# A change to a kernel

A Trainium2 kernel in raw Bass. Each change is traced through the code before it is run; then its result is given, and at the end why.

## The inputs

From the reference program:

~~~python
D_MODEL = 1024
BATCH = 1
SEQ = 256
DEPTH = 2
GRID_W = 64
CTX_LEN = 256
N_MIXERS = 2
N_POOL_LAYERS = (DEPTH + 1) // 2
N_DELTA_LAYERS = DEPTH // 2
NORM_EPS = 1e-6
POOL_WINDOWS = (2, 4, 8, 16)
N_POOL_GROUPS = 4
POOL_GROUP = D_MODEL // N_POOL_GROUPS
DN_HEADS = 8
DN_HEAD_DIM = D_MODEL // DN_HEADS
DN_CONV = 5
DN_CHUNK = 64
PEER_HEADS = 8
PEER_KEY_DIM = 256
PEER_N_KEYS = 128
PEER_N_EXPERTS = PEER_N_KEYS ** 2
PEER_TOPK = 16
PEER_BLOCK = 128
kernel_name = "hybrid_pool_deltanet_peer_dit"
_drawn_inputs = setup_inputs
def setup_inputs(seed: int = 0) -> dict:
    key = jax.random.key(seed)
    ks = jax.random.split(key, 24)
    D = D_MODEL
    f32 = jnp.float32
    nrm = lambda k, shape, s: jax.random.normal(k, shape, f32) * s
    dt = jnp.exp(jax.random.uniform(ks[13], (N_DELTA_LAYERS, 2, DN_HEADS), f32,
                                    minval=float(np.log(1e-3)), maxval=float(np.log(1e-1))))
    return {
        "x": nrm(ks[0], (BATCH, SEQ, D), 1.0),
        "c": nrm(ks[1], (BATCH, D), 1.0),
        "ctx": nrm(ks[2], (BATCH, CTX_LEN, D), 1.0),
        "c_ctx": nrm(ks[3], (D,), 1.0),
        "mod_w": nrm(ks[4], (DEPTH, D, 6 * D), 0.5 * D ** -0.5),
        "mod_b": nrm(ks[5], (DEPTH, 6 * D), 0.02),
        "norm1_g": 1.0 + nrm(ks[6], (DEPTH, D), 0.02),
        "norm2_g": 1.0 + nrm(ks[7], (DEPTH, D), 0.02),
        "pool_w": nrm(ks[8], (N_POOL_LAYERS, N_POOL_GROUPS, POOL_GROUP, POOL_GROUP), POOL_GROUP ** -0.5),
        "pool_scale": 1.0 + nrm(ks[9], (N_POOL_LAYERS, D), 0.1),
        "dn_w_in": nrm(ks[10], (N_DELTA_LAYERS, D, 4 * D + 4 * DN_HEADS), D ** -0.5),
        "dn_conv_w": nrm(ks[11], (N_DELTA_LAYERS, DN_CONV, 3 * D), DN_CONV ** -0.5),
        "dn_a_log": jnp.log(jax.random.uniform(ks[12], (N_DELTA_LAYERS, 2, DN_HEADS), f32, minval=1.0, maxval=16.0)),
        "dn_dt_bias": dt + jnp.log(-jnp.expm1(-dt)),
        "dn_norm_g": 1.0 + nrm(ks[14], (N_DELTA_LAYERS, DN_HEAD_DIM), 0.02),
        "dn_w_out": nrm(ks[15], (N_DELTA_LAYERS, D, D), D ** -0.5),
        "peer_wq": nrm(ks[16], (DEPTH, D, PEER_HEADS * PEER_KEY_DIM), D ** -0.5),
        "peer_keys": nrm(ks[17], (DEPTH, PEER_HEADS, 2, PEER_N_KEYS, PEER_KEY_DIM // 2), (PEER_KEY_DIM // 2) ** -0.5),
        "peer_u": nrm(ks[18], (DEPTH, PEER_N_EXPERTS, D), D ** -0.5),
        "peer_v": nrm(ks[19], (DEPTH, PEER_N_EXPERTS, D), 0.5),
        "final_g": 1.0 + nrm(ks[20], (D,), 0.02),
    }
def setup_inputs(seed=0):
    import zlib
    import numpy as np
    out = dict(_drawn_inputs(seed))
    spreads = {}
    factors = {'ctx': 3.055,
     'c_ctx': 4.378,
     'norm1_g': 4.146,
     'norm2_g': 3.287,
     'dn_norm_g': 8.0,
     'final_g': 2.952}
    for name, (base, spread) in spreads.items():
        noise = np.random.default_rng([zlib.crc32(name.encode()), seed]).standard_normal(out[name].shape)
        drawn = base * np.exp(spread * noise) if base else spread * noise
        out[name] = __import__('jax').numpy.asarray(drawn.astype(out[name].dtype))
    for name, factor in factors.items():
        out[name] = (out[name] * factor).astype(out[name].dtype)
    return out
~~~

## The kernel

This version passes the check below. Parts that the changes do not touch are left out, as marked.

~~~python
from contextlib import ExitStack
import numpy as np
import concourse.bass as bass
import concourse.mybir as mybir
F32 = mybir.dt.float32
F32R = mybir.dt.float32r
BF16 = mybir.dt.bfloat16
U32 = mybir.dt.uint32
I32 = mybir.dt.int32
ACT = mybir.ActivationFunctionType
ALU = mybir.AluOpType
AX = mybir.AxisListType
P = 128
D = 1024
NC = D // P
T = 256
# ... lines 17 to 21 left out
HEADS = 8
# ... lines 23 to 42 left out
AHEAD = 2
# ... lines 44 to 55 left out
def build(nc, a, out):
    ctx = ExitStack()
    with ctx:
        def sb(name, shape, dt=F32):
            return ctx.enter_context(nc.sbuf_tensor(name, shape, dt))
        def sem(name):
            return ctx.enter_context(nc.semaphore(name))
# ... lines 63 to 136 left out
        CH = P // 2
        NV = 2 * HEADS
# ... lines 139 to 141 left out
        BE = at(21504, NV, CH)
        EE = at(22528, NV, 2, CH)
        X = at(24576, NV, CH)
        UM = at(25600, 2, HEADS, P)
        WT = at(27648, 2, 2, HEADS, CH)
        KG = at(29696, 2, HEADS, P)
        DA = at(31744, NV, CH)
        DC = X
        AE = {2: [g4[d].rearrange("p (a b) -> p a b", a=HEADS) for d in range(2)],
              3: [DA[:, HEADS * d:HEADS * d + HEADS, :] for d in range(2)]}
        QG = {2: at(12288, 2, 2, HEADS, CH), 3: at(6144, 2, 2, HEADS, CH)}
        bt = at(20480, 2, HEADS)
        ident_b = at(20640, CH).bitcast(BF16)
        amask_b = at(20704, 2 * P).bitcast(BF16)[:, 0:4 * CH].rearrange("p (a b) -> p a b", a=4)
# ... lines 156 to 164 left out
        o_stats = EE.rearrange("p v a i -> p (v a i)")[:, 0:5 * 2 * HEADS].rearrange("p (k s h) -> p k s h", k=5, s=2)
# ... lines 166 to 168 left out
        C_EYE, C_STRICT, C_INCL, C_E0, C_LEV = 0, 1, 3, 5, 7
        def full_mask(i):
            return masks[:, P * i:P * (i + 1)]
        def chunk_mask(i, n=1):
            o = 5 * P + CH * i
            return masks[:, o:o + CH * n].rearrange("p (a b) -> p a b", a=n)
        BODIES = [(b // 2, (b % 2, 1 - b % 2)) for b in range(4)]
        GROUPS = [(0, 0), (1, 0), (0, 1), (1, 1)]
        def slot_of(b, st):
            return (b + st) % 2
        def slot_tokens(s, i):
            t0 = P * s if i == 0 else P * (1 - s) + CH
            return slice(t0, t0 + CH)
        def half(st, d):
            cc = st if d == 0 else 1 - st
            return cc, slice(CH * cc, CH * cc + CH)
        keys = region(80, (NQ, NKEYS))
        rt = region(108, (1024,))
        top_idx = region(105, (16, 3 * TOPK))
        top = [region(104, (16, TOPK))] + [top_idx[:, :, q * TOPK:(q + 1) * TOPK] for q in (2, 0, 1)]
        qT = region(96, (NQ, T))
        ytok = region(8, (NT, D))
        sq_c = region(16, (NC, T))
        hn_c = region(24, (NC, T))
        nrm_c = region(32, (NC, T))
        inv_c = region(40, (T,))
        std_c = region(41, (T,))
        h_ctx = region(24, (NC, T))
        sc = region(112, (2 * HEADS, 2, NKEYS))
        pY = ctx.enter_context(nc.psum_tensor("pY", [P, 4, 512], F32))
        pS_pair = ctx.enter_context(nc.psum_tensor("pS", [P, 2, 512], F32))
        pG_pair = ctx.enter_context(nc.psum_tensor("pG", [P, 2, 512], F32))
        pS = [pS_pair[:, i] for i in range(2)]
        pG = [pG_pair[:, i] for i in range(2)]
# ... lines 203 to 208 stand in the diff
        hi_ready = sem("hi_ready")
        lo_ready = sem("lo_ready")
        block_done = sem("block_done")
        evacuated = sem("evacuated")
        consts_in = sem("consts_in")
        cvec_in = sem("cvec_in")
        ident_in = sem("ident_in")
        c_hi = sem("c_hi")
        c_lo = sem("c_lo")
        mod_hi = sem("mod_hi")
        mod_lo = sem("mod_lo")
        tokens_in = [sem("ctx_tokens_in"), sem("x_tokens_in")]
        pool_w_in = sem("pool_w_in")
        window_in = [sem("ctx_window_in"), sem("x_window_in")]
        c_spilled = sem("c_spilled")
        chunks_ready = sem("chunks_ready")
        x_chunks = sem("x_chunks")
        x_hat = sem("x_hat")
        z_mm = sem("z_mm")
        z_sb = sem("z_sb")
        ready = sem("ready")
        silu_done = sem("silu_done")
        mod_in = [sem(f"mod_in{i}") for i in range(MOD_RING)]
        mod_done = sem("mod_done")
        row_ready = sem("row_ready")
        mods_T = sem("mods_T")
        mod_ready = sem("mod_ready")
        c_major_ready = sem("c_major_ready")
        c_row_out = sem("c_row_out")
        c_rows_in = sem("c_rows_in")
        mod_tile_in = sem("mod_tile_in")
# ... lines 240 to 300 left out
        def span_at(n):
            i = n if n < N_SPAN else n - N_SPAN
            return i // BITS, 2 * (i % QUAD) + i % BITS // QUAD
        def mod_slot(j):
            if j < RING:
                return raw[j][:, :, :].rearrange("p c e -> p (c e)").rearrange("p (c e) -> p c e", c=2)
            return region(44 + 4 * j, (2, GRP))
        U_PICKS = NE - RING - N_SPAN - N_HALF
        U_ROUTE = RING * 2 * HEADS
        NEG = -3.0e38
        consts2_in = sem("consts2_in")
        c_in = sem("c_in")
        ab_mm = sem("ab_mm")
        tap_first = sem("tap_first")
        silu_c = sem("silu_c")
        l2_sq = sem("l2_sq")
        l2_mm = sem("l2_mm")
        gl_x = sem("gl_x")
        gl_e = sem("gl_e")
        gl_done = sem("gl_done")
        logs_in = sem("logs_in")
        beta_in = sem("beta_in")
        tabs_built = sem("tabs_built")
        small_mm = sem("small_mm")
        trans_mm = sem("trans_mm")
        kt_sb = sem("kt_sb")
        vt_sb = sem("vt_sb")
        kk_mm = sem("kk_mm")
        tabs = sem("tabs")
        ex_ready = sem("ex_ready")
        diag = sem("diag")
        arg_mm = sem("arg_mm")
# ... lines 333 to 339 stand in the diff
        arg2_mm = sem("arg2_mm")
        ae1 = sem("ae1")
        ae2 = sem("ae2")
        att = sem("att")
        qb_mm = sem("qb_mm")
        er = sem("er")
        qg = sem("qg")
        kg = sem("kg")
        rp = sem("rp")
        x_ready = sem("x_ready")
        e_mm = sem("e_mm")
        e_sb = sem("e_sb")
        ew = sem("ew")
        w_mm = sem("w_mm")
        wt_sb = sem("wt_sb")
        u_mm = sem("u_mm")
        u_sb = sem("u_sb")
        ws_mm = sem("ws_mm")
        vn = sem("vn")
        ds_mm = sem("ds_mm")
        s_upd = sem("s_upd")
        o_done = sem("o_done")
        q_sq_in = sem("q_sq_in")
        o_sq = sem("o_sq")
        q_mm = sem("q_mm")
        o_added = sem("o_added")
        o_var_in = sem("o_var_in")
        o_std = sem("o_std")
        o_scaled = sem("o_scaled")
        o_T = sem("o_T")
        o_norm = sem("o_norm")
        y_res = sem("y_res")
        block = ctx.enter_context(nc.Block())
        KD = 2 * L0
        NKV = 2 * HEADS
        K2 = KD + NKV + NIN + NC
        E2 = 2 * (NQ + NE)
        E3 = E2 + NKV + NIN + NC
        class Chain:
            def __init__(self, eng, s):
                self.eng, self.s, self.n, self.base = eng, s, 0, None
            def loop(self, i, per):
                self.base, self.i, self.per, self.start = self.n, i, per, self.n
            def end(self, trips):
                assert self.n - self.base == self.per, (self.n - self.base, self.per)
                self.n, self.base = self.base + self.per * trips, None
            def link(self, ins):
                self.mark(ins)
                self.wait()
            def mark(self, ins):
                self.n += 1
                ins.then_inc(self.s, 1)
            def wait(self):
                self.eng.wait_ge(self.s, self.n if self.base is None else self.i * self.per + self.n)
        @block.sync
        def _(sp):
            sp.dma_start(c_vec, a["cT"]).then_inc(cvec_in, 16)
            def adaln_weights(n0, n1):
                for c in range(MOD_RING * n0, MOD_RING * n1):
                    if n0:
                        sp.wait_ge(mod_lo, c - MOD_RING + 1)
                    sp.dma_start(mod_slot(c % MOD_RING), a["mod_wT"][c]).then_inc(mod_in[c % MOD_RING], 16)
            sp.dma_start(ident[:, :], a["ident"]).then_inc(ident_in, 16)
            adaln_weights(0, 1)
            for dst, src in ((small[:, 0:DEPTH * NMOD], a["mod_bT"]),
                             (small[:, 96:96 + 2 * DEPTH * NC], a["gainT"]),
                             (pool_scale, a["pool_scaleT"])):
                sp.dma_start(dst, src).then_inc(consts_in, 16)
            sp.dma_start(res[1], a["ctxT"]).then_inc(tokens_in[0], 16)
            adaln_weights(1, 2)
            sp.dma_start(pool_w, a["pool_wT"]).then_inc(pool_w_in, 16)
            sp.dma_start(window[:, 8:16, :], a["window"][:, 8:16, :]).then_inc(window_in[0], 16)
# ... lines 412 to 452 left out
            stream(KD, W_IN + HEADS, NKV)
            stream(KD + NKV, W_IN, NIN)
            stream(KD + NKV + NIN, W_OUT, NC)
# ... lines 456 to 461 left out
        def _(act):
# ... lines 463 to 475 left out
            def norm_root(k):
# ... lines 477 to 479 left out
                s.activation(norm_std[k] if k < 4 else std_c if k == 4 else std, pG[1 if k < 3 else 0][:, 0:T], ACT.Sqrt,
                             bias=eps[:, :]).then_inc(std_ready, 1)
            def split_hi(n, k0, j):
# ... lines 483 to 487 left out
                s.copy(hi[slot][:, :, :], raw[slot][:, :, :]).then_inc(hi_ready, 1)
            def h_high(src, q):
                s.copy(h_hi[:, 4 * q:4 * q + 4, :], src[:, 4 * q:4 * q + 4, :]).then_inc(h_hi_ready, 1)
            def peer(g, k0, e0, last, after=None):
                preload(ACT.Gelu)
                def q_blocks(b0, nb):
                    with act.Fori(0, nb // RING) as n:
                        for j in range(RING):
                            split_hi(n, k0 + b0, j + AHEAD)
                            act.wait_ge(block_done, RING * n + (k0 + b0 + j + 1 + RING))
                            s.copy(qT[:, bass.ds(RING * n + (b0 + j), 1), :], pS[j % 2][:, 0:T].unsqueeze(1)).then_inc(evacuated, 1)
# ... lines 499 to 510 left out
                def u_blocks(b0, nb):
                    with act.Fori(0, nb // RING) as n:
                        for j in range(RING):
                            split_hi(n, k0 + NQ + b0, j + AHEAD)
                            act.wait_ge(block_done, RING * n + (k0 + NQ + b0 + j + 1 + RING))
                            s.activation(buf[:, bass.ds(RING * n + (b0 + j), 1), :], pS[j % 2][:, 0:T].unsqueeze(1), ACT.Gelu).then_inc(evacuated, 1)
                act.wait_ge(spilled, (32, 48, 64)[g])
                u_blocks(0, U_ROUTE)
                for j in range(RING):
# ... lines 520 to 525 left out
                    s.activation(buf[:, U_ROUTE + j, :], pY[:, j, 0:T], ACT.Gelu).then_inc(evacuated, 1)
# ... lines 527 to 536 left out
                def u_gelu(b):
                    act.wait_ge(block_done, k0 + NQ + b + 1 + RING)
                    s.activation(buf[:, b, :], pS[b % 2][:, 0:T], ACT.Gelu).then_inc(evacuated, 1)
# ... lines 540 to 557 left out
                def v_body(n, b0, peel):
                    for j in range(RING):
                        b = RING * n + (b0 + j) if n is not None else b0 + j
                        act.wait_ge(block_done, b + (kv + 1))
                        s.copy(w_h(j), buf[:, bass.ds(b, 1), :] if n is not None else buf[:, b:b + 1, :]).then_inc(w_hi, 1)
# ... lines 563 to 573 left out
                s.copy(ytok[:, 0, :], pY[:, 0:2, :].rearrange("p a b -> p (a b)")).then_inc(y_tok, 1)
# ... lines 575 to 581 left out
            def mod_parts(*groups):
                for c in (RING * m + j for m in groups for j in range(RING)):
# ... lines 584 to 586 left out
                    s.copy(hi[c % RING][:, :, :].rearrange("p c e -> p (c e)"), mod_slot(c % MOD_RING).rearrange("p c e -> p (c e)")).then_inc(mod_hi, 1)
            def mod_rows(*groups):
                for m in groups:
                    act.wait_ge(mod_done, m * RING + RING + MOD_RING)
                    s.copy(row[m % 2], pS[m % 2][0:4, :]).then_inc(row_ready, 1)
            def to_sbuf(k, *groups):
                for w in groups:
                    act.wait_ge(z_mm, 4 * k + w + 1)
                    s.copy(z_tok[1 - k][:, w].rearrange("p r c -> p (r c)"), pY[:, w, :]).then_inc(z_sb, 1)
            act.wait_ge(silu_done, 1)
            cs = small[:, 128:128 + 2 * NC].rearrange("p (c b) -> p c b", b=2)
            s.copy(c_parts[:, :, 0:2], cs).then_inc(c_hi, 1)
# ... lines 599 to 632 left out
            for f in range(2):
                to_sbuf(1, 2 * f, 2 * f + 1)
                act.wait_ge(chunks_ready, 4 + 2 * f + 2)
                s.copy(h_hi[:, 4 * f:4 * f + 4, :], nrm[:, 4 * f:4 * f + 4, :]).then_inc(h_hi_ready, 1)
# ... lines 637 to 639 left out
            def conv_blocks(k0, e0, w0, dst, nb, after=(None, None)):
# ... lines 641 to 647 left out
                def gate(n, i):
                    act.wait_ge(evacuated, RING * n + (2 + e0 + RING * i + RING))
# ... lines 650 to 661 left out
            KZ, EZ = KD + NKV + 3 * HEADS, E2 + NKV + 3 * HEADS
            def early_z(j):
                act.wait_ge(block_done, KZ + j + 1 + RING)
                s.copy(zs[:, j:j + 1, :], pS[j % 2][:, 0:T].unsqueeze(1)).then_inc(evacuated, 1)
            act.wait_ge(consts2_in, 16 * 7)
            conv_blocks(KD, E2, HEADS, conv_c, NKV,
                        (lambda: norm(5, res[0], lambda: act.wait_ge(fin_ready, 2)), lambda: norm_root(5)))
            act.wait_ge(silu_c, NKV // RING)
# ... lines 670 to 679 left out
            conv_blocks(KD + NKV, E2 + NKV, 0, conv_x, 3 * HEADS, (decay_logs, lambda: None))
            s.activation(k_sq[1], conv_x[:, HEADS:2 * HEADS], ACT.Square).then_inc(l2_sq, 1)
            for j in range(AHEAD):
                split_hi(None, KZ, j + AHEAD)
                early_z(j)
            act.wait_ge(l2_mm, 1)
            act.wait_ge(gl_done, 1)
            s.activation(logs, pG[1][:, P:P + 32].rearrange("p (a h) -> p a h", a=4), ACT.Ln, bias=eps[:, :], scale=float(D)).then_inc(logs_in, 1)
            preload(ACT.Exp)
            act.wait_ge(tabs_built, 1)
            s.activation(beta, lb_b, ACT.Exp).then_inc(beta_in, 1)
            def prepare(b, ph):
                if b % 2 == 0:
                    if b:
                        act.wait_ge(kg, b)
                    for t in range(2):
                        for f in range(2):
                            act.wait_ge(trans_mm, 2 * (b + t) + f + 1)
                            s.copy(KT[:, t, 4 * f:4 * f + 4], pY[:, f, :].rearrange("p (h i) -> p h i", i=P)).then_inc(kt_sb, 1)
                act.wait_ge(tabs, b + 1)
                s.activation(ex[:, b % 2], tab[:, b % 2], ACT.Exp).then_inc(ex_ready, 1)
                act.wait_ge(be1, b + 1)
                for d in range(2):
                    x = BE[:, HEADS * d:HEADS * d + HEADS, :]
                    s.activation(x, x, ACT.Exp).then_inc(be2, 1)
                if ph:
                    act.wait_ge(ae1, b - 1)
                    for d in range(2):
                        s.activation(AE[b][d], AE[b][d], ACT.Exp).then_inc(ae2, 1)
                    act.wait_ge(qb_mm, 2 * (b - 2) + 1)
                    s.activation(QG[b][:, 0], pY[:, 0:2, :].rearrange("p c (h i) -> p c h i", i=CH), ACT.Exp).then_inc(er, 1)
# ... lines 711 to 719 stand in the diff
            def levels(b):
                for lv in range(4):
# ... lines 722 to 728 stand in the diff
                    act.wait_ge(w_mm, 2 * b + q + 1)
                    for cc in range(2):
                        i = s.copy(WT[:, cc, :, 4 * q:4 * q + 4, :], pY[:, 2 * q + cc, :].rearrange("p (d h i) -> p d h i", d=2, h=4))
                    i.then_inc(wt_sb, 1)
            for b, (ph, tiles) in enumerate(BODIES):
                prepare(b, ph)
                levels(b)
            act.wait_ge(u_mm, 8)
            s.activation(q_sq, conv_x[:, 0:HEADS], ACT.Square).then_inc(q_sq_in, 1)
            preload(ACT.Silu)
            s.activation(zs[:, 0:RING], zs[:, 0:RING], ACT.Silu)
            kz = NKV + 3 * HEADS + RING
            def o_square(st, q):
                act.wait_ge(o_added, 2 * st + q + 1)
                s_ = slot_of(3, st)
                s.activation(o_sqs[:, s_, 4 * q:4 * q + 4], o_tok[:, s_, 4 * q:4 * q + 4], ACT.Square).then_inc(o_sq, 1)
            def o_roots(st, q):
                act.wait_ge(o_var_in, 2 * st + q + 1)
                s_ = slot_of(3, st)
                s.activation(o_root[:, s_, 4 * q:4 * q + 4], o_var[:, s_, 4 * q:4 * q + 4], ACT.Sqrt, bias=eps_q[:, :], scale=float(NC)).then_inc(o_std, 1)
            for j in range(RING):
                split_hi(None, KD + kz, j + AHEAD)
                act.wait_ge(block_done, KD + kz + j + 1 + RING)
                s.activation(zs[:, RING + j:RING + j + 1, :], pY[:, 3, 0:T].unsqueeze(1), ACT.Silu).then_inc(evacuated, 1)
                if j == 1:
                    act.wait_ge(kg, 4)
                    o_square(0, 0)
                    o_square(0, 1)
            preload(ACT.Sqrt)
            o_roots(0, 0)
            o_roots(0, 1)
# ... lines 760 to 762 left out
            for f in range(2):
                act.wait_ge(o_norm, f + 1)
                s.copy(h_hi[:, 4 * f:4 * f + 4, :], o_ch[:, 4 * f:4 * f + 4, :]).then_inc(h_hi_ready, 1)
            def square(c0, c1):
                s.activation(sq[:, c0:c1, :], res[0][:, c0:c1, :], ACT.Square).then_inc(squares, 1)
            for j in range(NC):
                split_hi(None, KD + NKV + NIN, j + AHEAD)
# ... lines 770 to 786 left out
        def _(ve):
# ... lines 788 to 801 left out
            def front_mods(k, s0, s1):
                ve.wait_ge(mods_T, 8 * s1)
                mods_add(0, s0 * NC, s1 * NC, pG[0][:, 16 * s0:16 * s1])
# ... lines 805 to 817 left out
            def norm_x(part):
# ... lines 819 to 821 left out
                elif part == 1:
# ... lines 823 to 829 left out
            def norm_ctx(part):
# ... lines 831 to 833 left out
                elif part == 1:
# ... lines 835 to 853 left out
            def y_moved(c):
                return (pS, pG)[c // 4][c // 2 % 2][:, (c % 2) * T:(c % 2) * T + T]
# ... lines 856 to 905 left out
            def route_unit(u, n, part):
# ... lines 907 to 920 left out
                elif part == 1:
# ... lines 922 to 927 left out
                elif part == 2:
# ... lines 929 to 944 left out
            def peer(g, k0, e0, last):
# ... lines 946 to 978 left out
                for i, st in enumerate(steps):
# ... lines 980 to 997 left out
                def gate_columns():
# ... lines 999 to 1001 left out
                    v.tensor_copy(pick_pairs[:, :, 0:OCTET], pairs(octets(pG[0][:, 0:T])))
                    v.tensor_copy(pick_pairs[:, :, OCTET:], pairs(octets(pG[0][:, T:2 * T])[:, :, QUAD:]))
                    link(v.tensor_copy(part3_pairs, pairs(octets(pG[1][:, 0:T])[:, :, QUAD:])))
# ... lines 1005 to 1041 left out
                ve.wait_ge(evacuated, 2 + e0 + NQ + NE)
# ... lines 1043 to 1096 left out
            def post_steps():
# ... lines 1098 to 1119 left out
                def gather(which, tile, hs, part):
# ... lines 1121 to 1124 left out
                    def f(g):
# ... lines 1126 to 1128 left out
                        elif part == 1:
                            link(v.tensor_tensor(hotm, hot, lst.unsqueeze(2).to_broadcast([P, HEADS // 2, TOPK, TOPK]), ALU.mult))
                        else:
                            link(v.tensor_reduce(dst.rearrange("p (h k) -> p h k", h=HEADS // 2), hotm, AX.X, ALU.add))
                    return f
                def softmax_out(g):
                    ve.wait_ge(exp_done, g + 1)
                    link(v.tensor_reduce(g16, val, AX.X, ALU.add))
# ... lines 1137 to 1172 left out
            def conv_section(c0, w0, dst, nb):
                with ve.Fori(0, nb // RING) as n:
                    ch.loop(n, RING * 3)
                    for j in range(RING):
# ... lines 1177 to 1184 left out
                        ins.then_inc(evacuated, 1)
# ... lines 1186 to 1192 left out
            conv_section(2 * RING, HEADS + 2 * RING, conv_c[:, 2 * RING:], NKV - 2 * RING)
# ... lines 1194 to 1196 left out
            link(v.tensor_tensor(glog, pG[1][:, 0:P].rearrange("p (a b) -> p a b", a=4), rows(0), ALU.mult))
# ... lines 1198 to 1202 left out
            link(v.tensor_copy(amask_b, chunk_mask(C_STRICT, 4)))
            conv_section(NKV, 0, conv_x[:, 0:2 * RING], 2 * RING)
# ... lines 1205 to 1216 left out
            v.memset(state[1], 0.0).then_inc(s_upd, 1)
            conv_section(NKV + 2 * RING, 2 * RING, conv_x[:, 2 * RING:], 3 * HEADS - 2 * RING)
# ... lines 1219 to 1227 left out
            eye = chunk_mask(C_EYE)
            def spread_rows(dst, col, signal):
                for d in range(2):
                    i = v.tensor_tensor(dst[:, HEADS * d:HEADS * d + HEADS, :], eye.to_broadcast([P, HEADS, CH]),
                                        col[:, d].unsqueeze(2).to_broadcast([P, HEADS, CH]), ALU.mult)
                i.then_inc(signal, 1)
            def of_dir(x, d):
                return x[:, HEADS * d:HEADS * d + HEADS, :]
# ... lines 1236 to 1240 left out
            def scan_update(b, st, q):
# ... lines 1242 to 1246 left out
                for d in range(2):
                    cc, _ = half(st, d)
                    for hh in range(4):
                        h = 4 * q + hh
                        i = v.scalar_tensor_tensor(state[d][:, h, :], state[d][:, h, :], ex[:, b % 2, d, 2 + cc, h:h + 1],
                                                   pG[d][:, P * hh:P * hh + P], ALU.mult, ALU.add)
                i.then_inc(s_upd, 1)
# ... lines 1254 to 1260 left out
            def output_stats(st, q):
# ... lines 1262 to 1264 left out
                link(v.tensor_reduce(o_sum[:, s_, c], o_sqs[:, s_, c], AX.X, ALU.add))
# ... lines 1266 to 1273 left out
            def output_gated(st, q):
# ... lines 1275 to 1278 left out
                for i in range(2):
                    tok = slot_tokens(s_, i)
                    ins = v.scalar_tensor_tensor(o_ch[:, c, tok], y[:, :, CH * i:CH * i + CH], out_g[:, 0:1], zs[:, c, tok], ALU.mult, ALU.mult)
# ... lines 1282 to 1285 left out
            def prepare(b, ph):
                scan = b > 0
                sm = (pY[:, 0, 0:64] if b else pG[0][:, 0:64]).rearrange("p (d k h) -> p d k h", d=2, k=4)
# ... lines 1289 to 1300 left out
                if ph:
# ... lines 1302 to 1305 left out
                    ve.wait_ge(arg_mm, b)
                spread_rows(DA, tb[:, :, 0], diag)
                if scan:
                    scan_vn(b - 1, 0, 0)
                    scan_vn(b - 1, 0, 1)
                if b % 2 == 0:
                    for t in range(2):
                        for f in range(2):
                            ve.wait_ge(trans_mm, 2 * (b + t) + f + 1)
                            v.tensor_copy(VT[:, t, 4 * f:4 * f + 4], pY[:, 2 + f, :].rearrange("p (h i) -> p h i", i=P)).then_inc(vt_sb, 1)
                if scan:
                    scan_update(b - 1, 0, 0)
                ve.wait_ge(arg_mm, b + 1)
                if b:
                    ve.wait_ge(u_mm, 2 * b)
                for d in range(2):
                    i = v.tensor_tensor(of_dir(BE, d), by_head(pY[:, d]), bt[:, d].unsqueeze(2).to_broadcast([P, HEADS, CH]), ALU.subtract)
                i.then_inc(be1, 1)
                if b in (1, 2):
                    scan_update(b - 1, 0, 1)
                if b == 2:
                    scan_vn(1, 1, 0)
                ve.wait_ge(kk_mm, b + 1)
                for d in range(2):
                    ve.wait_ge(be2, 2 * b + d + 1)
                    i = v.scalar_tensor_tensor(of_dir(BE, d), by_head(pY[:, 2 + d]), -1.0, of_dir(BE, d), ALU.mult, ALU.mult)
                ch.mark(i)
                if b == 1:
                    scan_vn(0, 1, 0)
                    scan_vn(0, 1, 1)
                ch.wait()
                link(v.tensor_tensor(BE, BE, eye.to_broadcast([P, NV, CH]), ALU.add))
# ... lines 1338 to 1343 stand in the diff
                if b > 1:
                    scan_vn(b - 1, 1, 1)
                if ph:
                    ve.wait_ge(w_mm, 2 * b)
                    spread_rows(DC, ctab, diag2)
                if scan:
                    scan_update(b - 1, 1, 0)
                if ph:
                    ve.wait_ge(arg2_mm, b - 1)
                    for d in range(2):
                        i = v.tensor_tensor(AE[b][d], by_head(pY[:, d]), bt[:, d].unsqueeze(2).to_broadcast([P, HEADS, CH]), ALU.subtract)
                    i.then_inc(ae1, 1)
                if scan:
                    scan_update(b - 1, 1, 1)
                if ph:
                    ve.wait_ge(kq_mm, b - 1)
                    for d in range(2):
                        ve.wait_ge(ae2, 2 * (b - 2) + d + 1)
# ... lines 1362 to 1376 stand in the diff
                for gi, (d, q) in enumerate(GROUPS):
                    g = HEADS * d + 4 * q
                    ve.wait_ge(e_mm, 20 * b + 16 + gi + 1)
                    per_row = lambda x: x[:, 4 * q:4 * q + 4].unsqueeze(2).to_broadcast([P, 4, CH])
                    v.tensor_tensor(X[:, g:g + 4, :], four(pY[:, gi]), per_row(ex[:, b % 2, d, 0]), ALU.mult)
                    v.tensor_tensor(BE[:, g:g + 4, :], four(pY[:, gi]), per_row(beta[:, b, d]), ALU.mult).then_inc(ew, 1)
                for q in range(2):
                    ve.wait_ge(u_mm, 2 * b + q + 1)
                    for st in range(2):
                        i = v.tensor_copy(UM[:, st, 4 * q:4 * q + 4, :], banks[2 * q + st].rearrange("p (h t) -> p h t", h=4))
                    i.then_inc(u_sb, 1)
            for b, (ph, tiles) in enumerate(BODIES):
                prepare(b, ph)
                levels(b, ph)
            for q in range(2):
                scan_vn(3, 0, q)
            ve.wait_ge(q_mm, 1)
            link(v.tensor_copy(q_sum, pY[:, 0, 0:2 * HEADS].rearrange("p (s h) -> p s h", s=2)))
            for q in range(2):
                scan_update(3, 0, q)
            for q in range(2):
                scan_vn(3, 1, q)
            output_stats(0, 0)
            output_stats(0, 1)
            add_output(3, 1, 0)
            output_scaled(0, 0)
            output_scaled(0, 1)
            output_stats(1, 0)
            add_output(3, 1, 1)
            output_scaled(1, 0)
            ve.wait_ge(evacuated, E3 + 2 - NC)
            output_gated(0, 0)
# ... lines 1409 to 1414 left out
            ve.wait_ge(lo_ready, KD + NKV + NIN + AHEAD + RING)
# ... lines 1416 to 1418 left out
            for j in range(NC):
                split_lo(None, KD + NKV + NIN, j + AHEAD)
                ve.wait_ge(block_done, KD + NKV + NIN + j + 1 + RING)
                x = res[0][:, j, :]
                v.scalar_tensor_tensor(x, pS[j % 2][:, 0:T], gate1[:, j:j + 1], x, ALU.mult, ALU.add).then_inc(evacuated, 1)
                ve.wait_ge(evacuated, E3 - NC + 2 + j + 1)
# ... lines 1425 to 1453 left out
        def _(pool):
# ... lines 1455 to 1474 left out
            def sum_squares(k, x):
                pool.wait_ge(squares, k + 1)
                for i, half in enumerate((4, 2, 1)):
# ... lines 1478 to 1516 left out
            pool.dma_start(masks[:, 0:5 * P + 17 * CH], a["masks"]).then_inc(consts2_in, 16)
# ... lines 1518 to 1524 left out
            lo_blocks(KD, NKV + NIN - RING)
            for b, (ph, tiles) in enumerate(BODIES):
                if ph:
# ... lines 1528 to 1533 left out
                pool.wait_ge(kt_sb, 4 * (ph + 1))
# ... lines 1535 to 1540 left out
            lo_blocks(KD + NKV + NIN - RING, RING)
# ... lines 1542 to 1556 left out
        def _(pe):
# ... lines 1558 to 1564 left out
            def products(*groups):
                for m in groups:
                    if m >= 2:
                        pe.wait_ge(row_ready, m - 1)
                    for j in range(RING):
                        pe.wait_ge(mod_lo, RING * m + j + 1)
                        for c in range(2):
                            for p, part in enumerate((hi[j], lo[j])):
# ... lines 1573 to 1575 left out
            def to_channels(*groups):
                for m in groups:
# ... lines 1578 to 1580 left out
                    for q in range(GRP // P):
                        t_.matmul(pG[0][:, 8 * m + 2 * q:8 * m + 2 * q + 2], row[m % 2][:, q * P:(q + 1) * P], both_parts,
                                  start=True, stop=True, skip_group_check=True).then_inc(mods_T, 1)
            def norm(k):
# ... lines 1585 to 1591 left out
                for c in range(nc):
                    mm = t_.matmul(pG[1 if k < 3 else 0][:, 0:T], ones_mean, (norm_sq[k] if k < 4 else sq_c if k == 4 else sq)[:, c, :],
# ... lines 1594 to 1636 left out
            t_.matmul(pS[0][:, 0:2], ones_mean, inv_d[:, :].to_broadcast([P, 2]), start=True, stop=True).then_inc(evacuated, 2)
            def s_block(n, k0, e0, j, out, banks, split=None):
                slot = (k0 + j) % RING
                pe.wait_ge(lo_ready, RING * n + (k0 + j + 1 + RING) if n is not None else k0 + j + 1 + RING)
                pe.wait_ge(evacuated, RING * n + (e0 + j + 3 - banks) if n is not None else e0 + j + 3 - banks)
# ... lines 1642 to 1657 left out
            def y_transposed(g):
                pe.wait_ge(y_tok, 2 * (g + 1))
                for c in range(NC):
                    for r in range(NT):
                        bank = (pS, pG)[c // 4][c // 2 % 2] if g == 1 else pY[:, c // 2]
                        mm = t_.transpose(bank[:, (c % 2) * T + r * P:(c % 2) * T + (r + 1) * P],
# ... lines 1664 to 1668 left out
            def peer(g, k0, e0, last):
# ... lines 1670 to 1679 left out
                pe.wait_ge(evacuated, 2 + e0 + NQ)
# ... lines 1681 to 1702 left out
                for dst, x in ((pG[0][:, 0:T], gi2), (pG[0][:, T:2 * T], gi1), (pG[1][:, 0:T], gate3)):
# ... lines 1704 to 1760 left out
                for o in range(N_OCT):
                    if o == 1:
                        pe.wait_ge(evacuated, 2 + e0 + NQ + NE)
# ... lines 1764 to 1791 left out
            def ab_project(k):
                for r in range(NT):
                    for c in range(NC):
                        mm = t_.matmul(pG[1][:, (2 * k + r) * 32:(2 * k + r + 1) * 32], (nrm if k else h_ctx)[:, c, r * P:(r + 1) * P], w_ab[:, c, :],
# ... lines 1796 to 1798 left out
            for j in range(RING):
                s_block(None, KD, E2, j, pY[:, j, 0:T], RING, None if j else 2)
                if j == 0:
                    y_transposed(1)
            conv_blocks(KD + RING, E2 + RING, RING)
            norm(5)
            conv_blocks(KD + 2 * RING, E2 + 2 * RING, NKV - 2 * RING)
# ... lines 1806 to 1810 left out
            conv_blocks(KD + NKV, E2 + NKV, 3 * HEADS)
            def early_z(j):
                s_block(None, KD + NKV + 3 * HEADS, E2 + NKV + 3 * HEADS, j, pS[j % 2][:, 0:T], 2)
# ... lines 1814 to 1816 left out
            for i in range(4):
                for h in range(HEADS):
                    mm = t_.matmul(pG[1][:, P + HEADS * i + h:P + HEADS * i + h + 1], k_sq[i // 2][:, h, (i % 2) * P:(i % 2 + 1) * P], inv_d[:, :],
                                   start=True, stop=True, skip_group_check=True)
            mm.then_inc(l2_mm, 1)
            def late_z(j):
                k = NKV + 3 * HEADS + RING
                s_block(None, KD + k, E2 + k, j, pY[:, 3, 0:T], 1)
            def query_sums():
                for h in range(HEADS):
                    for s_ in range(2):
                        for i, r in enumerate(HALVES):
                            mm = mm1(pY[r, 0, HEADS * s_ + h:HEADS * s_ + h + 1], q_sq[:, h, slot_tokens(s_, i)], w_q[:, :])
                mm.then_inc(q_mm, 1)
            def output_channels(st, q):
                s_ = slot_of(3, st)
                pe.wait_ge(o_scaled, 2 * st + q + 1)
                for hh in range(4):
                    mm = t_.transpose(pY[:, 2 * st + q, P * hh:P * hh + P], o_tok[:, s_, 4 * q + hh, :], ident[:, :])
                mm.then_inc(o_T, 1)
            def mm1(o, l, x, start=True, stop=True):
                return t_.matmul(o, l, x, start=start, stop=stop, skip_group_check=True)
            HALVES = [slice(0, CH), slice(CH, P)]
            def scan_ws(b, st, q):
# ... lines 1841 to 1843 left out
                pe.wait_ge(s_upd, max(1, n))
                for hh in range(4):
                    for d in range(2):
                        cc, r = half(st, d)
                        mm = mm1(pS[q][r, P * hh:P * hh + P], WT[:, cc, d, 4 * q + hh, :], state[d][:, 4 * q + hh, :])
                mm.then_inc(ws_mm, 1)
            def scan_ds(b, st, q):
                n = 4 * b + 2 * st + q
                ph, tiles = BODIES[b]
                pe.wait_ge(vn, n + 1)
                pe.wait_ge(s_upd, min(n + 1, 15))
                pe.wait_ge(kg, b + 1)
                if ph:
                    pe.wait_ge(att, b - 1)
                    pe.wait_ge(qg, 2 * (b - 1))
                    for hh in range(4):
                        for d in range(2):
                            cc, r = half(st, d)
                            mm1(pS[q][r, P * hh:P * hh + P], QG[b][:, d, cc, 4 * q + hh, :], state[d][:, 4 * q + hh, :], stop=False)
                        for d in range(2):
                            _, r = half(st, d)
                            mm = mm1(pS[q][r, P * hh:P * hh + P], AE[b][d][r, 4 * q + hh, :], UM[r, st, 4 * q + hh, :], start=False)
# ... lines 1866 to 1868 left out
                for hh in range(4):
                    for d in range(2):
                        _, r = half(st, d)
                        h = 4 * q + hh
                        mm = mm1(pG[d][:, P * hh:P * hh + P], KG[r, d, h, :], UM[r, st, h, :])
                mm.then_inc(ds_mm, 1)
            def inner(b, d):
                ph, tiles = BODIES[b]
                kx = conv_x[:, HEADS:2 * HEADS] if ph else conv_c[:, 0:HEADS]
                t0 = tiles[d] * P
                return kx, [slice(t0 + CH * cc, t0 + CH * cc + CH) for cc in range(2)]
            def prepare(b, ph, tiles):
# ... lines 1881 to 1883 left out
                for d in range(2):
                    g_ = glog[:, tiles[d] + 2 * ph, 16 * d:16 * d + 8]
                    for k, m in enumerate((M_CUM + d, M_CHUNK, M_SEG, M_SEG + 1)):
                        o = 32 * d + 8 * k
                        mm = mm1(pY[:, 0, o:o + 8] if b else pG[0][:, o:o + 8], full_mask(m), g_)
# ... lines 1889 to 1892 left out
                if b % 2 == 0:
                    kx, vx = (conv_x[:, HEADS:2 * HEADS], conv_x[:, 2 * HEADS:]) if ph else (conv_c[:, 0:HEADS], conv_c[:, HEADS:])
# ... lines 1895 to 1905 left out
                pe.wait_ge(kt_sb, 4 * ph + 4)
                pe.wait_ge(vt_sb, 4 * ph + 4)
                for d in range(2):
                    kx, cols = inner(b, d)
                    for h in range(HEADS):
                        for cc, r in enumerate(HALVES):
                            mm = mm1(pY[r, 2 + d, CH * h:CH * h + CH], kx[:, h, cols[cc]], kx[:, h, cols[cc]])
# ... lines 1913 to 1916 left out
                for d in range(2):
                    o = by_head(pY[:, d])
                    mm1(o, full_mask(M_CHUNK), DA[:, HEADS * d:HEADS * d + HEADS, :], stop=False)
                    mm = mm1(o, ident_b, amask_b[:, d:d + 1, :].to_broadcast([P, HEADS, CH]), start=False)
# ... lines 1921 to 1923 left out
                        early_z(j)
                if scan:
                    scan_ds(b - 1, 0, 1)
                    scan_ws(b - 1, 1, 0)
                if b == 2:
                    scan_ws(1, 1, 1)
                    scan_ds(1, 1, 0)
                if ph:
                    pe.wait_ge(b_ready, b + 1)
                    for d in range(2):
                        kx, cols = inner(b, d)
                        for h in range(HEADS):
                            for cc, r in enumerate(HALVES):
                                mm = mm1(pY[r, 2 + d, CH * h:CH * h + CH], kx[:, h, cols[cc]], conv_x[:, h, cols[cc]])
                    mm.then_inc(kq_mm, 1)
                if b in (1, 3):
                    scan_ws(b - 1, 1, 1)
                    scan_ds(b - 1, 1, 0)
                if ph:
                    pe.wait_ge(diag2, b - 1)
                    for d in range(2):
                        o = by_head(pY[:, d])
                        mm1(o, full_mask(M_CHUNK), DC[:, HEADS * d:HEADS * d + HEADS, :], stop=False)
                        mm = mm1(o, ident_b, amask_b[:, 2 + d:3 + d, :].to_broadcast([P, HEADS, CH]), start=False)
                    mm.then_inc(arg2_mm, 1)
                if ph:
                    scan_ds(b - 1, 1, 1)
                def columns(d, bank):
                    for cc in range(2):
                        mm = mm1(by_head(pY[:, bank + cc]), full_mask(M_SEG + cc), DC[:, HEADS * d:HEADS * d + HEADS, :])
                    mm.then_inc(qb_mm, 1)
# ... lines 1955 to 1968 stand in the diff
                if b == 1:
                    scan_ds(0, 1, 1)
            def levels(b, ph, tiles):
                pe.wait_ge(et_sb, 2 * b + 2)
                for lv in range(5):
                    for gi, (d, q) in enumerate(GROUPS):
# ... lines 1975 to 1982 stand in the diff
                        mm.then_inc(rp, 1)
                    if lv == 0 and ph:
                        pe.wait_ge(er, 2 * (b - 1))
                    for gi, (d, q) in enumerate(GROUPS):
                        g = HEADS * d + 4 * q
# ... lines 1988 to 1998 stand in the diff
                    for d in range(2):
                        for hh in range(4):
                            for cc, r in enumerate(HALVES):
                                o = T * d + CH * hh
                                mm = mm1(pY[:, 2 * q + cc, o:o + CH], KT[r, tiles[d], 4 * q + hh, :], X[r, HEADS * d + 4 * q + hh, :])
                    mm.then_inc(w_mm, 1)
                    for d in range(2):
                        for hh in range(4):
                            for st in range(2):
                                _, r = half(st, d)
                                mm = mm1(banks[2 * q + st][r, P * hh:P * hh + P], BE[r, HEADS * d + 4 * q + hh, :], VT[r, tiles[d], 4 * q + hh, :])
                    mm.then_inc(u_mm, 1)
            pe.wait_ge(gl_done, 1)
            pe.wait_ge(silu_c, (NKV + 3 * HEADS) // RING)
            for b, (ph, tiles) in enumerate(BODIES):
                prepare(b, ph, tiles)
                levels(b, ph, tiles)
            pe.wait_ge(wt_sb, 8)
            for st in range(2):
                for q in range(2):
                    scan_ws(3, st, q)
                for q in range(2):
                    late_z(2 * st + q)
                    if st == 0 and q == 0:
                        pe.wait_ge(q_sq_in, 1)
                        query_sums()
                    scan_ds(3, st, q)
                if st:
                    output_channels(0, 0)
                    output_channels(0, 1)
            pe.wait_ge(evacuated, E3 + 2 - NC)
            output_channels(1, 0)
            output_channels(1, 1)
            def square_sum(count, c):
                pe.wait_ge(squares, count)
                return t_.matmul(pG[0][:, 0:T], ones_mean, sq[:, c, :], start=(c == 0), stop=(c == NC - 1), skip_group_check=True)
            for j in range(NC):
                s_block(None, KD + NKV + NIN, E3 - NC, j, pS[j % 2][:, 0:T], 2, None if j else 4)
# ... lines 2037 to 2048 left out
def chunk_masks():
# ... lines 2050 to 2060 left out
    for lv in range(1, 6):
        m += [level(2 ** lv, 0), level(2 ** lv, 1)]
# ... lines 2063 to 2131 left out
~~~

## The check

Each version is built for the chip and then run in the instruction-level simulator with its race detector on. The run must end, and the outputs must be finite and agree with the reference within bounds. A version can fail by a data race, a semaphore race, a deadlock, NaN or inf, wrong values, a read of memory that it has not written, or a refusal by the build. The simulator fills memory that was never written with NaN and refuses most reads of bytes that still belong to an earlier tile.

## Change 1, to the kernel above

~~~diff
--- before.py
+++ after.py
@@ -203,6 +203,8 @@
         banks = [pS[0], pS[1], pG[0], pG[1]]
         def by_head(bank):
             return bank.rearrange("p (h i) -> p h i", h=HEADS)
+        def four(bank):
+            return bank[:, 0:T].rearrange("p (h i) -> p h i", h=4)
         ones_mean = inv_d[:, :].to_broadcast([P, P])
         q_weight = w_q[:, :].to_broadcast([P, P])
         raw_in = [sem(f"raw_in{i}") for i in range(RING)]
@@ -333,7 +335,6 @@
         be1 = sem("be1")
         be2 = sem("be2")
         b_ready = sem("b_ready")
-        et_mm = sem("et_mm")
         et_sb = sem("et_sb")
         kq_mm = sem("kq_mm")
         diag2 = sem("diag2")
@@ -711,9 +712,6 @@
                 if b == 0:
                     for j in range(AHEAD, RING):
                         early_z(j)
-                act.wait_ge(et_mm, b + 1)
-                for d in range(2):
-                    s.copy(EE[:, HEADS * d:HEADS * d + HEADS, 1, :], by_head(pG[d] if ph else pY[:, d])).then_inc(et_sb, 1)
                 if ph:
                     act.wait_ge(qb_mm, 2 * (b - 2) + 2)
                     s.activation(QG[b][:, 1], pY[:, 2:4, :].rearrange("p c (h i) -> p c h i", i=CH), ACT.Exp).then_inc(er, 1)
@@ -722,7 +720,7 @@
                     for gi, (d, q) in enumerate(GROUPS):
                         act.wait_ge(e_mm, 20 * b + 4 * lv + gi + 1)
                         g = HEADS * d + 4 * q
-                        s.copy(EE[:, g:g + 4].rearrange("p v a i -> p (v a i)"), pY[:, gi, :]).then_inc(e_sb, 1)
+                        s.copy(EE[:, g:g + 4, 1, :], four(pY[:, gi])).then_inc(e_sb, 1)
                     if b == 0 and lv < AHEAD:
                         split_hi(None, KZ + RING, lv)
                 for q in range(2):
@@ -1338,6 +1336,9 @@
                 for d in range(2):
                     i = v.tensor_tensor(of_dir(EE[:, :, 0], d), of_dir(BE, d), chunk_mask(C_E0 + d).to_broadcast([P, HEADS, CH]), ALU.mult)
                 i.then_inc(b_ready, 1)
+                ve.wait_ge(b_ready, b + 1)
+                for d in range(2):
+                    v.transpose(of_dir(EE[:, :, 1], d), of_dir(EE[:, :, 0], d)).then_inc(et_sb, 1)
                 if b == 3:
                     scan_update(2, 0, 1)
                     scan_vn(2, 1, 0)
@@ -1362,15 +1363,17 @@
                         i = v.tensor_tensor(AE[b][d], by_head(pY[:, 2 + d]), AE[b][d], ALU.mult)
                     i.then_inc(att, 1)
             def levels(b, ph):
-                four = lambda bank: bank[:, 0:T].rearrange("p (h i) -> p h i", h=4)
                 if ph:
                     ve.wait_ge(qb_mm, 2 * (b - 2) + 2)
                 for lv in range(5):
+                    if lv:
+                        for gi, (d, q) in enumerate(GROUPS):
+                            g = HEADS * d + 4 * q
+                            ve.wait_ge(e_mm, 20 * b + 4 * lv - 4 + gi + 1)
+                            v.transpose(EE[:, g:g + 4, 0, :], four(pY[:, gi]))
                     for gi, (d, q) in enumerate(GROUPS):
                         g = HEADS * d + 4 * q
                         ve.wait_ge(rp, 20 * b + 4 * lv + gi + 1)
-                        if lv:
-                            ve.wait_ge(e_mm, 20 * b + 4 * lv - 4 + gi + 1)
                         v.tensor_tensor(X[:, g:g + 4, :], four(banks[gi]), chunk_mask(C_LEV + 2 * lv + d).to_broadcast([P, 4, CH]), ALU.mult).then_inc(x_ready, 1)
                 ve.wait_ge(ex_ready, b + 1)
                 ve.wait_ge(beta_in, 1)
@@ -1955,14 +1958,6 @@
                 if ph:
                     pe.wait_ge(ae1, b - 1)
                     columns(0, 0)
-                pe.wait_ge(b_ready, b + 1)
-                if ph:
-                    pe.wait_ge(s_upd, 4 * b + 1)
-                for d in range(2):
-                    for h in range(HEADS):
-                        for r in HALVES:
-                            mm = mm1((pG[d] if ph else pY[:, d])[r, CH * h:CH * h + CH], EE[r, HEADS * d + h, 0, :], chunk_mask(C_EYE)[r, 0, :])
-                mm.then_inc(et_mm, 1)
                 if ph:
                     pe.wait_ge(att, b - 1)
                     columns(1, 2)
@@ -1975,8 +1970,10 @@
                         g = HEADS * d + 4 * q
                         if lv:
                             pe.wait_ge(e_sb, 16 * b + 4 * (lv - 1) + gi + 1)
-                        elif b == 1 and gi == 2:
-                            pe.wait_ge(s_upd, 5)
+                        elif b == 3 and gi < 2:
+                            pe.wait_ge(s_upd, 4 * b + gi)
+                        elif b and gi == 2:
+                            pe.wait_ge(s_upd, 4 * b + 1)
                         for hh in range(4):
                             for r in HALVES:
                                 mm = mm1(banks[gi][r, CH * hh:CH * hh + CH], BE[r, g + hh, :], EE[r, g + hh, 1, :])
@@ -1988,11 +1985,8 @@
                         pe.wait_ge(x_ready, 20 * b + 4 * lv + gi + 1)
                         for hh in range(4):
                             for r in HALVES:
-                                o = P * hh if lv < 4 else CH * hh
-                                mm = mm1(pY[r, gi, o:o + CH], X[r, g + hh, :], EE[r, g + hh, 0, :])
-                            if lv < 4:
-                                for r in HALVES:
-                                    mm = mm1(pY[r, gi, P * hh + CH:P * hh + P], EE[r, g + hh, 0, :], X[r, g + hh, :])
+                                e, x = EE[r, g + hh, 0, :], X[r, g + hh, :]
+                                mm = mm1(pY[r, gi, CH * hh:CH * hh + CH], *((e, x) if lv < 4 else (x, e)))
                         mm.then_inc(e_mm, 1)
                 for q in range(2):
                     pe.wait_ge(ew, 4 * b + 2 * q + 2)
~~~

### Trace

**Step 1, hunks in order.**
- `four(bank)` moves to build scope: columns 0:256 of a bank as 4×64.
- Semaphore `et_mm` is dropped.
- ACT `prepare`: the wait on `et_mm` and the copies into `EE[..,1,:]` go.
- ACT `levels`: the copy fills only `EE[:, g:g+4, 1, :]` from `four(pY[:, gi])`.
- DVE `prepare`: after `b_ready`, two `v.transpose` write `EE[:, :, 1]`, with `et_sb` +1 each.
- DVE `levels`: for lv 1..4, four transposes of `pY[:, gi]` into `EE[..,0,:]`; the `e_mm` wait moves to them.
- PE `prepare`: the identity products go, with waits `b_ready` and `s_upd` 4b+1.
- PE `levels`: new `s_upd` waits before writes to `banks[gi]`.
- PE `levels`: one product per half, (e, x) for lv<4 and (x, e) for lv 4, at `CH*hh`.

**Step 2, algebra.** A matmul gives lhsT.T @ rhs. Formerly slot 0 received XᵀE and slot 1 received EᵀX, each the transpose of the other. Now PE gives EᵀX, ACT stores it in slot 1, and DVE stores its transpose XᵀE in slot 0. At lv 4 the operands are (X, E), so `pY` holds XᵀE at `CH*hh`, as the old lv 4 did. The values agree if the transpose is a full one.

**Step 3, is the transpose full?** The Trainium skill, on the VectorE transpose paths, says that DVE transposes 32×32 blocks independently. Each matrix here is 64×64, so blocks off the 32-diagonal would stay misplaced. The masks answer this: `for lv in range(1, 6)` adds `level(2 ** lv, ..)` with sizes 2, 4, 8, 16, 32. The initial E, from `C_E0`, precedes level(2), so it is confined to 2-blocks. Merging at size 2 gives 4-blocks after lv 0, then 8, 16, and 32 after lv 3. The transposes at lv 1..4 take the results of lv 0..3, at most 32-blocks. The 64-block result of lv 4 is never transposed. The body of `level` is left out, but its sizes and the five-step doubling fit. Partition halves begin at 0 and 64, and free runs are 64 long, so blocks align with 32. The transpose is full on all nonzero data.

**Step 4, operand legality.** Input and output are fp32. The destination is SBUF; the source is SBUF or PSUM, which VectorE may read. Free sizes are 512 and 256 with inner runs of 64, multiples of 32. The slot stride of 128 elements is an ordinary pattern. No printed rule forbids these forms.

**Step 5, the initial slot 1.** DVE waits `b_ready >= b+1` on its own write before reading slot 0, which covers the same-engine read-after-write. Each trip adds 2 to `et_sb`: 2, 4, 6, 8, matching PE's `et_sb, 2 * b + 2`. Could the write overtake the previous body's readers? DVE passed `e_mm, 20*b+16+gi+1` there, after PE had read both slots. ACT's last slot-1 write was awaited by PE through `e_sb` before `rp`, which DVE also awaited. Both are ordered.

**Step 6, levels, b=0.** At lv 0, `rp` 1..4 leads to `x_ready` 1..4 and then `e_mm` 1..4. At lv 1, DVE waits `e_mm` 1..4 and transposes; ACT waits the same values and copies; PE awaits `e_sb` 1..4 before reading slot 1. PE reads slot 0 only after `x_ready` 5..8, whose X instructions follow all four transposes on the in-order DVE. That wait also keeps PE from overwriting `pY[:, gi]` before the transpose has read it. ACT's read is covered by `e_sb`. X is rewritten after all `e_mm` of the previous level. A middle trip, b=2 lv 3: `e_mm` 49..52, `e_sb` 41..44, `x_ready` 53..56. The last, b=3 lv 4: `e_mm` 73..76 feeds the transposes and `e_sb` 61..64 exists, 16 per body. No wait runs ahead of its source.

**Step 7, removed PE waits.** `b_ready` is implied by `et_sb`. The old `s_upd, 4*b+1` guarded the banks. The memset gives 1, so update n gives n+2; 4b+1 covers update 4b−1. For gi=2 (`pG[0]`) the new wait takes 5, 9, 13, and gi=3 follows in PE order. At b=2, `pS` was last read by `scan_vn(1,1,·)`, and `scan_ds(1,1,1)` awaits `vn` 8. At b=3, `scan_ds(2,1,q)` also puts outputs into `pS[q]`; gi=0 waits 12, update (2,1,0), and gi=1 waits 13, update (2,1,1). Whether the output is read before that update's increment stands in left-out lines; the old wait of 13 relied on the same order for q=1. At b=0, `pG[0]` is read for the tables before `et_sb`.

**Step 8, `pY` before lv 0.** For b<2, the kk readers precede `b_ready` and so `et_sb`. For b≥2, `att` guards banks 2 and 3, and `er, 2*(b-1)` guards the exponentials: 2 at b=2, 4 at b=3. ACT no longer blocks on `et_mm`, and nothing else used it.

**Step 9, does a cycle arise?** DVE's new wait is met by its own preceding instruction. PE's `s_upd` needs updates whose `scan_ds` is issued earlier in PE order, and DVE performs them before `levels`. At b=1 the PE wait for 5 needs (0,1,1), fed by `scan_ds(0,1,1)` just before `levels`. No cycle.

**Step 10, ACT and DVE on one bank.** Both wait for the same `e_mm` and then read `pY[:, gi]`: ACT into slot 1, DVE into slot 0. Nothing orders the two reads. The Trainium skill's PSUM page says that even a ScalarE read against a VectorE read in one bank and quadrant raises a collision on silicon. The bytes are only read, so there is no conflicting write and values do not depend on order. A detector of memory races need not report two reads; one that models bank collisions would. This stays the open risk.

**Step 11, weighing.** Algebra, block sizes, counts and bank reuse all close. The riskiest new access is the DVE transpose of `pY[:, gi]` beside ACT's copy. Against PE's rewriting it is closed by `pe.wait_ge(x_ready, 20 * b + 4 * lv + gi + 1)`; against ACT only its being a read helps. The forecast is a pass, with a bank conflict as the leading alternative.

Verdict before the run: it passes the check (chance of passing: 68 in 100).

### Result

The version failed with a data race.

~~~text
PsumBankConflict: PSUM bank conflict (core 0): PE WRITE(pS) and the earlier Activation READ(pS) both use PSUM bank 4, partitions 0-31, and nothing orders them: the earlier instruction is Activation instruction #1491 and engine PE is only synchronized with Activation instructions through #1490.
Prior Instruction I-2653 : ACT TensorCopy wait:S[block_done]>=591 out=[dt.float32@buf_set+8704:[[32768, 128], [1, 256]]] in=[dt.float32@pS_set:[[1024, 128], [1, 256]]]  update:S[evacuated]++1
Current Instruction I-15560 :  PE Matmult wait:S[et_sb]>=2 out=[dt.float32@pS_set:[[1024, 64], [1, 64]]] in=[dt.float32@buf_set+22592:[[32768, 64], [1, 64]], dt.float32@buf_set+21504:[[32768, 64], [1, 64]]] start_tensor_calc=True stop_tensor_calc=True tile_size=(64, 64) tile_position=(0, 0) 
~~~

## Trying a fix

PE's write to `pS[0]` (bank 4) waits `et_sb>=2`; the prior read is ACT's copy from `pS`, which waits `block_done>=591` and adds to `evacuated`, as `early_z` does. PE is ordered with ACT only through #1490; this is #1491. Before the change ACT raised `et_sb` after `early_z(j)` for `range(AHEAD, RING)`. Moving that increment to DVE removed the order with ACT. Body 0 must wait for all RING evacuations: `E2 + NKV + 3 * HEADS + RING + 2`, the count `late_z(0)` already uses. Placed after `et_sb`, the wait covers `pS[0]` and `pS[1]` once. The same missing order shows in step 10: ACT and DVE both read `pY[:, gi]` after `e_mm`. Making DVE wait for `e_sb` orders those reads and still implies `e_mm`.

~~~diff
--- before.py
+++ after.py
@@ -1370,5 +1370,5 @@
                         for gi, (d, q) in enumerate(GROUPS):
                             g = HEADS * d + 4 * q
-                            ve.wait_ge(e_mm, 20 * b + 4 * lv - 4 + gi + 1)
+                            ve.wait_ge(e_sb, 16 * b + 4 * (lv - 1) + gi + 1)
                             v.transpose(EE[:, g:g + 4, 0, :], four(pY[:, gi]))
                     for gi, (d, q) in enumerate(GROUPS):
@@ -1966,4 +1966,6 @@
             def levels(b, ph, tiles):
                 pe.wait_ge(et_sb, 2 * b + 2)
+                if b == 0:
+                    pe.wait_ge(evacuated, E2 + NKV + 3 * HEADS + RING + 2)
                 for lv in range(5):
                     for gi, (d, q) in enumerate(GROUPS):
~~~

PE now writes the `pS` banks only after both last `early_z` copies, whose blocks it issued earlier, so no cycle arises. The `e_sb` counts match PE's own wait, 16 per body, and ACT's copies need nothing from the next DVE level. At b=2 and b=3 the wait on `att` already follows the scan updates. What remains is the value of the block transpose and left-out lines, so a pass is likely. Chance of passing: 82 in 100.

The patched version passed the check.

The pass bears out that `evacuated` supplies the missing order, and that order is real, so it cures the reported fault; the patched version was not run on a chip. One wait covers both `pS` banks, so gi = 0 also waits for the `pS[1]` copy; a separate wait before each of gi = 0 and gi = 1 would serve. The `e_sb` wait keeps ACT's copy and DVE's transpose of one bank apart; a copy and a transpose of different banks may still overlap. No run tested that hunk alone, so whether the check needs it is not shown.

## Why change 1 failed

The deciding rule is on the PSUM page: two engines on one bank and quadrant need an order. An increment on a compute instruction vouches for earlier compute work on the engine that raises it. ACT's strict FIFO had protected these lines; DVE's `et_sb` carries ACT only through its `be2` waits, ahead of `early_z(j)`. On a chip, overlapping accesses raise `PSUM_COLLISION` with wrong read data, and a PE write that lands first corrupts `zs`.

The trace in hindsight. Step 7 went wrong. For b = 0 it checked only "`pG[0]` is read for the tables before `et_sb`", never `banks[0]` and `banks[1]`, which are `pS[0]` and `pS[1]`. Step 8 closed ACT with "ACT no longer blocks on `et_mm`, and nothing else used it", without asking what `et_sb` had proved when ACT raised it. The printed `for j in range(AHEAD, RING):` with `early_z(j)`, directly above the deleted copies, showed the lost cover.

Step 10 saw ACT and DVE reading `pY[:, gi]` unordered and cited the page that reads also collide, yet it concluded that "values do not depend on order"; by that page colliding readers mostly get wrong data. Step 11 leaned on "only its being a read helps", and its "counts and bank reuse all close" is false for bank reuse, since step 7 had left two banks unchecked. By that page the unordered reads are a second fault on a chip. The message does not show it, and the check's verdict on it alone was not obtained. The patched version lacks it: DVE waits for `e_sb` before it transposes `pY[:, gi]`.

The `s_upd` counts in step 7 hold.

To carry over. When a semaphore's increment moves to another engine, list every earlier access that its waiters were ordered after through the old engine, by its queue order or by its own waits. Check each one against the PSUM banks that the waiters then read or write, and against the SBUF bytes where either side writes, including in the first trip.
